# A change to a kernel

A Trainium2 kernel in Tile for eight cores. Each change is traced through the code before it is run; then its result is given, and at the end why.

## The reference

~~~python
import math
import jax, jax.numpy as jnp
from jax import lax
import numpy as np
D_MODEL = 1024
BATCH = 1
SEQ = 512
DEPTH = 1
D_MIX = D_MODEL
D_SSM = D_MIX // 2
D_FNO = D_MIX - D_SSM
SSM_GROUP = 16
N_SSM_GROUPS = D_SSM // SSM_GROUP
SSM_STATE = 64
N_FOURIER_GROUPS = 4
FOURIER_GROUP = D_FNO // N_FOURIER_GROUPS
DT_MIN = 1e-3
DT_MAX = 1e-1
PEER_HEADS = 8
PEER_NKEYS = 128
PEER_EXPERTS = PEER_NKEYS * PEER_NKEYS
PEER_TOPK = 16
PEER_QDIM = 256
PEER_HALF = PEER_QDIM // 2
PEER_BLOCK = 128
RMS_EPS = 1e-6
kernel_name = "hybrid_s5_fnet_peer_encoder_block"
def rmsnorm(x, g):
    xf = x.astype(jnp.float32)
    y = xf * lax.rsqrt(jnp.mean(xf * xf, axis=-1, keepdims=True) + RMS_EPS)
    return (y * g.astype(jnp.float32)).astype(x.dtype)
def _ssm_combine(e_i, e_j):
    a_i, b_i = e_i
    a_j, b_j = e_j
    return a_j * a_i, a_j * b_i + b_j
def s5_scan(u, a_re, a_im, log_step, b_re, b_im, c_re, c_im, reverse):
    f32 = jnp.float32
    lam = lax.complex(a_re.astype(f32), a_im.astype(f32))
    step = jnp.exp(log_step.astype(f32))[:, None]
    lam_bar = jnp.exp(lam * step)
    b = lax.complex(b_re.astype(f32), b_im.astype(f32))
    b_bar = ((lam_bar - 1.0) / lam)[..., None] * b
    c = lax.complex(c_re.astype(f32), c_im.astype(f32))
    bu = jnp.einsum("gpc,bsgc->bsgp", b_bar, u.astype(jnp.complex64))
    a = jnp.broadcast_to(lam_bar, (1, u.shape[1]) + lam_bar.shape)
    _, states = lax.associative_scan(_ssm_combine, (a, bu), axis=1, reverse=reverse)
    return jnp.einsum("gcp,bsgp->bsgc", c, states).real
def token_mixer(h, w_in, ssm_a_re, ssm_a_im, ssm_log_step, ssm_b_re, ssm_b_im,
                ssm_c_re, ssm_c_im, ssm_d, w_glu, w_fourier, w_out):
    bsz, seq, _ = h.shape
    f32 = jnp.float32
    z = h @ w_in
    u = z[..., :D_SSM].astype(f32).reshape(bsz, seq, N_SSM_GROUPS, SSM_GROUP)
    y = (s5_scan(u, ssm_a_re[0], ssm_a_im[0], ssm_log_step[0], ssm_b_re[0], ssm_b_im[0],
                 ssm_c_re[0], ssm_c_im[0], reverse=False)
         + s5_scan(u, ssm_a_re[1], ssm_a_im[1], ssm_log_step[1], ssm_b_re[1], ssm_b_im[1],
                   ssm_c_re[1], ssm_c_im[1], reverse=True)
         + ssm_d.astype(f32) * u)
    y = jax.nn.gelu(y.reshape(bsz, seq, D_SSM), approximate=False)
    y_ssm = (y * jax.nn.sigmoid(y @ w_glu.astype(f32))).astype(h.dtype)
    f = z[..., D_SSM:].astype(f32).reshape(bsz, seq, N_FOURIER_GROUPS, FOURIER_GROUP)
    f = jnp.fft.fft2(f, axes=(1, 3), norm="ortho").real.astype(h.dtype)
    y_fno = jnp.einsum("bsgc,gcd->bsgd", f, w_fourier).reshape(bsz, seq, D_FNO)
    return jnp.concatenate([y_ssm, y_fno], axis=-1) @ w_out
def peer_ffn(h, w_query, sub_keys, expert_u, expert_v):
    bsz, seq, d = h.shape
    tokens = h.reshape(-1, PEER_BLOCK, d)
    def block(xb):
        t = xb.shape[0]
        q = (xb @ w_query).reshape(t, PEER_HEADS, 2, PEER_HALF)
        scores = jnp.einsum("thpd,hpkd->thpk", q, sub_keys).astype(jnp.float32)
        s_val, s_idx = lax.top_k(scores, PEER_TOPK)
        cand = s_val[:, :, 0, :, None] + s_val[:, :, 1, None, :]
        cand_idx = s_idx[:, :, 0, :, None] * PEER_NKEYS + s_idx[:, :, 1, None, :]
        n_cand = PEER_TOPK * PEER_TOPK
        top_val, top_pos = lax.top_k(cand.reshape(t, PEER_HEADS, n_cand), PEER_TOPK)
        expert_idx = jnp.take_along_axis(cand_idx.reshape(t, PEER_HEADS, n_cand), top_pos, axis=-1)
        gate = jax.nn.softmax(top_val, axis=-1)
        u_sel = expert_u[expert_idx]
        v_sel = expert_v[expert_idx]
        pre = jnp.einsum("thkd,td->thk", u_sel, xb).astype(jnp.float32)
        act = (jax.nn.gelu(pre, approximate=False) * gate).astype(xb.dtype)
        return jnp.einsum("thk,thkd->td", act, v_sel)
    return lax.map(block, tokens).reshape(bsz, seq, d)
def setup_float32(seed: int = 0) -> dict:
    key = jax.random.key(0)
    ks = jax.random.split(key, 20)
    nrm = jax.random.normal
    G, P, Cg = N_SSM_GROUPS, SSM_STATE, SSM_GROUP
    n_idx = jnp.arange(P, dtype=jnp.float32)
    x = nrm(ks[0], (BATCH, SEQ, D_MODEL), jnp.float32)
    norm1_g = 1.0 + 0.02 * nrm(ks[1], (DEPTH, D_MODEL), jnp.float32)
    w_in = nrm(ks[2], (DEPTH, D_MODEL, D_MIX), jnp.float32) * D_MODEL ** -0.5
    ssm_a_re = -0.5 + 0.01 * nrm(ks[3], (DEPTH, 2, G, P), jnp.float32)
    ssm_a_im = math.pi * n_idx + 0.01 * nrm(ks[4], (DEPTH, 2, G, P), jnp.float32)
    ssm_log_step = jax.random.uniform(ks[5], (DEPTH, 2, G), jnp.float32,
                                      math.log(DT_MIN), math.log(DT_MAX))
    b_scale = (2.0 * Cg) ** -0.5
    ssm_b_re = nrm(ks[6], (DEPTH, 2, G, P, Cg), jnp.float32) * b_scale
    ssm_b_im = nrm(ks[7], (DEPTH, 2, G, P, Cg), jnp.float32) * b_scale
    c_scale = P ** -0.5
    ssm_c_re = nrm(ks[8], (DEPTH, 2, G, Cg, P), jnp.float32) * c_scale
    ssm_c_im = nrm(ks[9], (DEPTH, 2, G, Cg, P), jnp.float32) * c_scale
    ssm_d = nrm(ks[10], (DEPTH, G, Cg), jnp.float32)
    w_glu = nrm(ks[11], (DEPTH, D_SSM, D_SSM), jnp.float32) * D_SSM ** -0.5
    w_fourier = nrm(ks[12], (DEPTH, N_FOURIER_GROUPS, FOURIER_GROUP, FOURIER_GROUP),
                    jnp.float32) * FOURIER_GROUP ** -0.5
    w_out = nrm(ks[13], (DEPTH, D_MIX, D_MODEL), jnp.float32) * D_MIX ** -0.5
    norm2_g = 1.0 + 0.02 * nrm(ks[14], (DEPTH, D_MODEL), jnp.float32)
    w_query = nrm(ks[15], (DEPTH, D_MODEL, PEER_HEADS * PEER_QDIM), jnp.float32) * D_MODEL ** -0.5
    sub_keys = nrm(ks[16], (DEPTH, PEER_HEADS, 2, PEER_NKEYS, PEER_HALF), jnp.float32) * PEER_HALF ** -0.5
    expert_u = nrm(ks[17], (DEPTH, PEER_EXPERTS, D_MODEL), jnp.float32) * D_MODEL ** -0.5
    expert_v = nrm(ks[18], (DEPTH, PEER_EXPERTS, D_MODEL), jnp.float32) * PEER_HEADS ** -0.5
    final_g = 1.0 + 0.02 * nrm(ks[19], (D_MODEL,), jnp.float32)
    return {"x": x, "norm1_g": norm1_g, "w_in": w_in, "ssm_a_re": ssm_a_re,
            "ssm_a_im": ssm_a_im, "ssm_log_step": ssm_log_step, "ssm_b_re": ssm_b_re,
            "ssm_b_im": ssm_b_im, "ssm_c_re": ssm_c_re, "ssm_c_im": ssm_c_im,
            "ssm_d": ssm_d, "w_glu": w_glu, "w_fourier": w_fourier, "w_out": w_out,
            "norm2_g": norm2_g, "w_query": w_query, "sub_keys": sub_keys,
            "expert_u": expert_u, "expert_v": expert_v, "final_g": final_g}
def reference_float32(x, norm1_g, w_in, ssm_a_re, ssm_a_im, ssm_log_step, ssm_b_re, ssm_b_im,
              ssm_c_re, ssm_c_im, ssm_d, w_glu, w_fourier, w_out, norm2_g, w_query,
              sub_keys, expert_u, expert_v, final_g):
    for layer in range(DEPTH):
        h = rmsnorm(x, norm1_g[layer])
        x = x + token_mixer(h, w_in[layer], ssm_a_re[layer], ssm_a_im[layer],
                            ssm_log_step[layer], ssm_b_re[layer], ssm_b_im[layer],
                            ssm_c_re[layer], ssm_c_im[layer], ssm_d[layer], w_glu[layer],
                            w_fourier[layer], w_out[layer])
        h = rmsnorm(x, norm2_g[layer])
        x = x + peer_ffn(h, w_query[layer], sub_keys[layer], expert_u[layer], expert_v[layer])
    return rmsnorm(x, final_g)
_drawn_inputs = setup_float32
def setup_float32(seed=0):
    import zlib
    import numpy as np
    out = dict(_drawn_inputs(seed))
    spreads = {}
    factors = {'norm1_g': 2.806,
     'ssm_a_re': 64.0,
     'final_g': 8.041,
     'ssm_b_re': 2.685,
     'ssm_b_im': 2.727,
     'ssm_c_re': 2.715,
     'ssm_c_im': 2.677,
     'norm2_g': 4.136}
    for name, (base, spread) in spreads.items():
        noise = np.random.default_rng([zlib.crc32(name.encode()), seed]).standard_normal(out[name].shape)
        drawn = base * np.exp(spread * noise) if base else spread * noise
        out[name] = __import__('jax').numpy.asarray(drawn.astype(out[name].dtype))
    for name, factor in factors.items():
        out[name] = (out[name] * factor).astype(out[name].dtype)
    return out
def setup_inputs():
    return {k: jnp.asarray(v).astype(jnp.bfloat16) for k, v in setup_float32(0).items()}
def reference(**inputs):
    out = reference_float32(**{k: v.astype(jnp.float32) for k, v in inputs.items()})
    return jax.tree.map(lambda v: v.astype(jnp.bfloat16), out)
~~~

## The kernel

This version passes the check below. Parts that the changes do not touch are left out, as marked.

~~~python
import math
import ml_dtypes
import numpy as np
import concourse.bass as bass
from concourse import mybir
A = mybir.AluOpType
AF = mybir.ActivationFunctionType
BF = mybir.dt.bfloat16
F32 = mybir.dt.float32
U32 = mybir.dt.uint32
ET = mybir.EngineType
U16 = mybir.dt.uint16
PSUM = bass.MemoryType.PSUM
G8 = [list(range(8))]
ALL8 = ("core_a", "core_b", "hbm")
MAGIC = 12582912.0
NEG = -3.0e38
SEGS = [(0, 1, 16), (1, 1, 8), (2, 2, 5), (4, 4, 3), (8, 8, 1)]
NCAND = sum(n * m for _, n, m in SEGS)
def input_shard_spec():
    return {
        "ssm_a_re": (None, None, ALL8, None),
# ... lines 23 to 34 left out
    }
def _consts():
    bf = ml_dtypes.bfloat16
    n = np.arange(128)
    cc = np.cos(2 * np.pi * np.outer(n, n) / 128) / 16
    sc = np.sin(2 * np.pi * np.outer(n, n) / 128) / 16
    ew = np.zeros((128, 240))
    ew[np.arange(16), 112 + np.arange(16)] = 1.0
    e4 = (n[None, :] % 4 == n[:, None]).astype(np.float32)
    cbf = np.concatenate([np.eye(128), cc, sc, ew, e4], axis=1).astype(bf)
    tab = np.zeros((128, 4, 2, 257))
    s = np.arange(257)
    for lo in range(2):
        for tau in range(4):
            t = np.arange(64) * 8 + 2 * tau + lo
            ang = 2 * np.pi * (np.outer(t, s) % 512) / 512
            tab[lo * 64:(lo + 1) * 64, tau, 0] = np.cos(ang) / 16
            tab[lo * 64:(lo + 1) * 64, tau, 1] = -np.sin(ang) / 16
    tab = tab.astype(bf)
    kidx = np.zeros((4, 82))
    torder = np.array([0, 2, 4, 6, 1, 3, 5, 7])
    for d in range(2):
        for q in range(2):
            k = np.arange(9) if d == 0 else 8 - np.arange(9)
            w = 7 - torder if d == 0 else torder
            kidx[d * 2 + q] = np.concatenate([k, w, [1], 8 * np.arange(64)])
    kidx = np.broadcast_to(kidx.reshape(1, -1), (128, 328))
    pm = (n[:, None] % 64 == n[None, :] % 64) / 1024.0
    bo = (n[:, None] // 4 == n[None, :] // 4) / 1024.0
    cf = np.concatenate([pm, bo[:, :64]], axis=1).astype(np.float32)
    return cbf, tab, cf, kidx.astype(bf)
def kernel(tc, ins, outs):
    nc = tc.nc
    V, P, S, T = nc.vector, nc.gpsimd, nc.scalar, nc.tensor
    cbf_np, tab_np, cf_np, ck_np = _consts()
    cbf_d = nc.inline_tensor(cbf_np, name="c_bf")
    tab_d = nc.inline_tensor(tab_np, name="c_tab")
    cf_d = nc.inline_tensor(cf_np, name="c_f")
    ck_d = nc.inline_tensor(ck_np, name="c_k")
    x = ins["x"][0]
    out = outs[0][0]
    SIZE = {BF: 2, F32: 4, U32: 4}
    def bc(ap, dim, shape):
        return ap.unsqueeze(dim).to_broadcast(shape)
    def pe_t(o, i, idn):
        T.transpose(o, i, idn)
    with (
# ... lines 82 to 84 left out
        tc.tile_pool(name="ps", bufs=2, space=PSUM) as pp,
        tc.tile_pool(name="dr", bufs=1, space=bass.MemoryType.DRAM) as dp,
        tc.manual_schedule(engines={ET.PE, ET.Activation, ET.DVE, ET.Pool}),
    ):
        def ps_tp():
            return pp.tile([128, 1024], BF, name="tp", tag="tp")
        def ps_mm():
            return pp.tile([128, 512], F32, name="mm", tag="mm")
        def ps_acc(dt=F32):
            return pp.tile([128, 512 if dt == F32 else 1024], dt, name="acc", tag="acc", bufs=4)
        def warm(n):
            w_ = ps_acc()
            for _ in range(n):
                T.matmul(w_[:, 0:512], lhsT=ident, rhs=cbf[:, 0:512], start=True, stop=True)
        class Region:
            def __init__(self, off, size):
                self.off, self.end = off, off + size
                self.cur = off
            def tile(self, name, shape, dt=F32):
                n = SIZE[dt]
                for d in shape[1:]:
                    n *= d
                n = (n + 31) // 32 * 32
                assert self.cur + n <= self.end, (name, self.cur + n - self.end)
                t_ = sp.tile(shape, dt, name=name, offset=self.cur)
                self.cur += n
                return t_
            def sub(self, size):
                r = Region(self.cur, size)
                self.cur += size
                assert self.cur <= self.end
                return r
            def again(self):
                return Region(self.off, self.end - self.off)
        class Exchange:
            def __init__(self, outs_, n=1):
                self.cm = tc.collective(replica_groups=G8, shared_outs=[o[:] for o in outs_], sems=n)
                self.cc, self.outs, self.n = self.cm.__enter__(), outs_, []
            def send(self, dst, src, **kw):
                self.n.append(self.cc.remote_dma_broadcast_einops(
                    dst, src, remote_sem=self.cc.sems[len(self.n)], **kw))
            def close(self):
                for sem, n, o in zip(self.cc.sems, self.n, self.outs):
                    self.cc.wait_inc(sem, n, acquire=[o[:]])
                self.cm.__exit__(None, None, None)
        mem = Region(0, 207 * 1024 + 864)
        K = 1024
        cbf = mem.tile("cbf", [128, 752], BF)
        cf = mem.tile("cf", [128, 192])
        ck = mem.tile("ck", [128, 328], BF)
        ident = cbf[:, 0:128]
        ut_off = mem.cur
        UT = mem.tile("UT", [128, 8, 2048], BF)
        h2T = mem.tile("h2T", [128, 8, 64], BF)
        x2 = mem.tile("x2", [128, 512])
        gfin = mem.tile("gfin", [64, 256], BF)
        mhalf = mem.tile("mhalf", [128, 4])
        kiota = mem.tile("kiota", [128, 128], U32)
        rH, rV, rU, rQ, rS, rW, rG, rT, rX = (
            mem.sub(8 * K), mem.sub(32 * K), mem.sub(32 * K), mem.sub(36 * K), mem.sub(5 * K),
            mem.sub(16 * K), mem.sub(8 * K), mem.sub(8 * K), mem.sub(8 * K))
        rM = mem
        x2d = dp.tile([64, 1024], F32, name="x2d")
        bm = rH.tile("bm", [128, 4, 2, 2, 128], BF)
        cm = rH.tile("cm", [128, 4, 2, 2, 128], BF)
        xT = rV.tile("xT", [128, 4, 8, 128], BF)
        win_s = rV.tile("win_s", [128, 8, 64], BF)
        win_f = rV.tile("win_f", [128, 8, 128], BF)
        winT = rV.tile("winT", [128, 1024], BF)
        W = rV.tile("W", [128, 8, 192], BF)
        rWt = rV.sub(4 * 2304)
        wtmp = [rWt.tile(f"w{i}", [128, 4, 9, 16]) for i in range(4)]
        wc = rV.tile("wc", [128, 4, 2, 8, 16], BF)
        rVa = rV.sub(4 * K + 640)
        rVc = rQ.again()
        U = [rU.tile(f"U{i}", [128, 4, 1024], BF) for i in range(4)]
        wq = rS.tile("wq", [128, 8, 256], BF)
        sk = rS.tile("sk", [128, 2, 128], BF)
        skT = rS.tile("skT", [128, 2, 128], BF)
        wout = rW.tile("wout", [128, 8, 1024], BF)
        wglu = rG.tile("wglu", [64, 8, 512], BF)
        tab = rT.tile("tab", [128, 4, 2, 257], BF)
        mixT = rT.tile("mixT", [128, 8, 64], BF)
        x_sb = rX.tile("x_sb", [128, 4, 1024], BF)
        xown = rM.tile("xown", [128, 512], BF)
        rMr = rM.sub(3 * K + 512)
        rMt = rM.sub(2 * K)
        lsr = rM.tile("lsr", [128, 4], BF)
        are = rM.tile("are", [128, 4], BF)
        aim = rM.tile("aim", [128, 4], BF)
        br = rM.tile("br", [128, 2, 4, 16], BF)
        cl = rM.tile("cl", [128, 2, 2, 64], BF)
        dv = rM.tile("dv", [128, 4], BF)
        grow = rM.tile("grow", [16, 128], BF)
        g12 = rM.tile("g12", [128, 16], BF)
        g1, g2 = g12[:, 0:8], g12[:, 8:16]
        gf4 = rM.tile("gf4", [4, 256], BF)
        wf_raw = rM.tile("wf_raw", [128, 64], BF)
        ztab = rM.tile("ztab", [128, 2])
        for g in range(2):
            src = ins["ssm_log_step"][0].rearrange("d (q g) -> g d q", g=2)[g]
            (nc.scalar, nc.sync)[g].dma_start(
                out=lsr[g * 64:(g + 1) * 64, :].rearrange("p (d q) -> p d q", d=2),
                in_=bc(src, 0, [64, 2, 2]),
            )
        for eng, t_, nm in ((nc.sync, aim, "ssm_a_im"), (nc.gpsimd, are, "ssm_a_re")):
            eng.dma_start(
                out=t_[:].rearrange("p (d q) -> p d q", d=2),
# ... lines 193 to 198 left out
        for ri, nm in ((0, "ssm_b_re"), (1, "ssm_b_im")):
# ... lines 200 to 202 left out
            )
        ex1 = Exchange([mixT])
        xv = x.rearrange("(c tau lo) d -> lo c tau d", tau=4, lo=2)
        def load_x(th_):
            for lo in range(2):
                nc.sync.dma_start(out=x_sb[lo * 64:(lo + 1) * 64, 2 * th_:2 * th_ + 2, :],
                                  in_=xv[lo][:, 2 * th_:2 * th_ + 2, :])
        nc.sync.dma_start(out=cbf[:], in_=cbf_d[:])
        load_x(0)
        for i, nm in enumerate(("norm1_g", "norm2_g")):
            nc.sync.dma_start(out=grow[8 * i:8 * i + 8, :], in_=ins[nm][0].rearrange("(a p) -> a p", p=128))
        pid = nc.sync.partition_id()
        w_in = ins["w_in"][0].rearrange("(a p) c -> p a c", p=128)
        gpair = nc.s_assert_within((pid >> 1) * 128 + 512, 512, 896,
                                   skip_runtime_bounds_check_because="pid < 8")
        nc.sync.dma_start(out=win_f[:], in_=w_in[:, :, bass.ds(gpair, 128)])
        nc.sync.dma_start(out=wf_raw[:], in_=ins["w_fourier"][0, 0])
        nc.sync.dma_start(out=win_s[:], in_=w_in[:, :, bass.ds(pid * 64, 64)])
# ... lines 221 to 228 left out
        def after(dma, inst):
            tc.add_manual_dep(dma.ins, inst.ins.name,
                              mybir.DependencyInfo(mybir.DependencyClass.Sync, mybir.DependencyReason.DATA),
                              reason="keeps the DMA queues free for an exchange")
        def load_u(b, inst=None, i0=0, i1=4):
            for i in range(i0, i1):
                d_ = nc.sync.dma_start(out=U[b][:, i, :], in_=ue[b, i])
                if inst is not None:
                    after(d_, inst)
# ... lines 238 to 251 left out
        def ut(n):
            e, x = n // 2 * 2, n % 2
            tpu_ = ps_acc(BF)
            for a in range(4):
                for i in range(2):
                    pe_t(tpu_[:, (a * 2 + i) * 128:(a * 2 + i + 1) * 128],
                         U[e // 4][:, e % 4 + i, (x * 4 + a) * 128:(x * 4 + a + 1) * 128], ident)
            return lambda evac: evac(out=UT[:, 4 * x:4 * x + 4, e * 128:(e + 2) * 128], in_=tpu_[:].rearrange("p (a k) -> p a k", a=4))
        P.memset(mhalf[:], -0.5)
        epst = rM.tile("epst", [128, 1])
        P.memset(epst[:], 1e-6)
        st = rM.tile("st", [128, 4, 2, 64], BF)
# ... lines 264 to 266 left out
        step = rM.tile("step", [128, 4])
        ar = rM.tile("ar", [128, 4])
        at = rM.tile("at", [128, 4])
        den = rM.tile("den", [128, 2, 4])
        tm = rM.tile("tm", [128, 4])
        ari = rM.tile("ari", [128, 2, 4])
        kix = ck[:].rearrange("p (a k) -> p a k", a=4)
        mag = rM.tile("mag", [128, 4, 20])
        S.activation(step[:], lsr[:], AF.Exp)
        V.tensor_tensor(out=ar[:], in0=are[:], in1=step[:], op=A.mult)
        V.tensor_tensor(out=mag[:], in0=bc(ar[:], 2, [128, 4, 20]), in1=kix[:, :, 0:20], op=A.mult)
        V.scalar_tensor_tensor(out=at[:], in0=aim[:], scalar=1.0 / (2 * math.pi), in1=step[:],
                               op0=A.mult, op1=A.mult)
        S.activation(mag[:], mag[:], AF.Exp)
        S.activation(ztab[:, 1:2], ztab[:, 0:1], AF.Sin)
        def trig(reg, lo_, n):
            an = reg.tile(f"an{n}", [128, 2, 4, n])
            rnd = reg.tile(f"rnd{n}", [128, 2, 4, n])
            return (
                lambda e: e.tensor_tensor(out=an[:, 0], in0=bc(at[:], 2, [128, 4, n]),
                                          in1=kix[:, :, lo_:lo_ + n], op=A.mult),
                lambda e: e.tensor_scalar(out=an[:, 1], in0=an[:, 0], scalar1=0.25, scalar2=None, op0=A.add),
                lambda e: e.tensor_scalar(out=rnd[:], in0=an[:], scalar1=MAGIC, scalar2=MAGIC, op0=A.add,
                                          op1=A.subtract),
                lambda e: e.tensor_tensor(out=an[:], in0=an[:], in1=rnd[:], op=A.subtract),
                lambda dst: S.activation(dst[:], an[:], AF.Sin, scale=6.2831845),
            )
        trs = rM.tile("trs", [128, 2, 4, 18])
        trr = rMr.tile("trr", [128, 2, 4, 64])
# ... lines 296 to 300 left out
        V.tensor_tensor(out=den[:, 0], in0=are[:], in1=are[:], op=A.mult)
        V.tensor_tensor(out=tm[:], in0=aim[:], in1=aim[:], op=A.mult)
        ts_[1](V)
        V.tensor_tensor(out=den[:, 0], in0=den[:, 0], in1=tm[:], op=A.add)
# ... lines 305 to 308 left out
        V.tensor_tensor(out=ari[:, 0], in0=are[:], in1=den[:, 0], op=A.mult)
        V.tensor_tensor(out=ari[:, 1], in0=aim[:], in1=den[:, 0], op=A.mult)
        ss = rM.tile("ss", [128, 4])
        rst = rM.tile("rst", [128, 4])
        junk = rMt.again().tile("junk", [128, 1024], BF)
        def xt(tau, tpx):
            for a in range(8):
                pe_t(tpx[:, a * 128:(a + 1) * 128], x_sb[:, tau, a * 128:(a + 1) * 128], ident)
            return lambda e: e(out=xT[:, tau].rearrange("p a t -> p (a t)"), in_=tpx[:])
        def sq(tau):
            S.activation(junk[:], x_sb[:, tau, :], AF.Square, accum_out=ss[:, tau:tau + 1])
# ... lines 320 to 325 left out
        cw = rM.tile("cw", [128, 128], BF)
# ... lines 327 to 333 left out
        S.copy(out=cw[:], in_=cw_ps[:, 0:128])
        S.copy(out=winT[:, 0:512], in_=tpw[0][:, 0:512])
        xev0(S.copy)
        xev1(S.copy)
        pw = rM.tile("pw", [128, 2, 4, 18])
        npw = rM.tile("npw", [128, 2, 4, 9])
        V.tensor_tensor(out=pw[:, 1], in0=mag[:, :, 0:18], in1=trs[:, 0], op=A.mult)
        V.tensor_tensor(out=pw[:, 0], in0=mag[:, :, 0:18], in1=trs[:, 1], op=A.mult)
        t1 = rM.tile("t1", [128, 4, 4])
        cc_ = rM.tile("cc_", [128, 3, 4])
        V.tensor_tensor(out=t1[:, 1], in0=pw[:, 1, :, 17], in1=ari[:, 1], op=A.mult)
        V.tensor_tensor(out=t1[:, 3], in0=pw[:, 1, :, 17], in1=ari[:, 0], op=A.mult)
        V.scalar_tensor_tensor(out=t1[:, 0], in0=pw[:, 0, :, 17], scalar=-1.0, in1=ari[:, 0], op0=A.add, op1=A.mult)
        V.scalar_tensor_tensor(out=t1[:, 2], in0=pw[:, 0, :, 17], scalar=-1.0, in1=ari[:, 1], op0=A.add, op1=A.mult)
        V.tensor_tensor(out=cc_[:, 0], in0=t1[:, 0], in1=t1[:, 1], op=A.add)
        V.tensor_tensor(out=cc_[:, 2], in0=t1[:, 3], in1=t1[:, 2], op=A.subtract)
        V.tensor_tensor(out=cc_[:, 1], in0=t1[:, 2], in1=t1[:, 3], op=A.subtract)
        bb = rM.tile("bb", [128, 2, 4, 16])
        tb = rM.tile("tb", [128, 2, 4, 16])
        V.tensor_tensor(out=bb[:], in0=br[:], in1=cc_[:, 0].unsqueeze(1).unsqueeze(3).to_broadcast([128, 2, 4, 16]),
                        op=A.mult)
        V.tensor_tensor(out=tb[:], in0=br[:, ::-1], in1=bc(cc_[:, 1:3], 3, [128, 2, 4, 16]), op=A.mult)
        V.tensor_scalar(out=npw[:], in0=pw[:, :, :, 0:9], scalar1=-1.0, scalar2=None, op0=A.mult)
        V.tensor_tensor(out=bb[:], in0=bb[:], in1=tb[:], op=A.add)
        def outer(eng, o, scal, mat, n):
            eng.tensor_tensor(
                out=o, in0=bc(scal, 3, [128, 4, n, 16]), in1=bc(mat, 2, [128, 4, n, 16]), op=A.mult
            )
# ... lines 362 to 366 left out
        V.tensor_copy(out=g12[:], in_=tpg[:, 0:16])
        P.tensor_tensor(out=W[:, :, 0:64], in0=win_s[:], in1=bc(g1, 2, [128, 8, 64]), op=A.mult)
        V.tensor_copy(out=winT[:, 512:1024], in_=tpw[1][:, 0:512])
# ... lines 370 to 374 left out
        V.tensor_tensor(out=wc[:, :, 0], in0=w1, in1=w2, op=A.subtract)
        tr_[2](V)
        V.tensor_copy(out=cl[:, :, 1, :], in_=cl[:, :, 0, :])
# ... lines 378 to 385 left out
        xev2(V.tensor_copy)
        rVb = rVa.again()
        csel = rVb.tile("csel", [128, 2, 4, 16])
        for g in range(2):
# ... lines 390 to 393 left out
            )
        V.tensor_tensor(out=wc[:, :, 1], in0=w3, in1=w4, op=A.add)
        xev3(V.tensor_copy)
        sq(2)
        sq(3)
        V.tensor_scalar(out=rst[:], in0=ss[:], scalar1=1.0 / 1024, scalar2=1e-6, op0=A.mult, op1=A.add)
        clm = rVb.tile("clm", [128, 4, 2, 9, 16], BF)
        rV2 = Region(rQ.off + 8 * K, 9 * K)
        v1, v2, v3, v4 = [rV2.tile(f"v{i}", [128, 4, 9, 16]) for i in range(4)]
        outer(P, v3[:], npw[:, 1], csel[:, 0], 9)
        P.tensor_tensor(out=rst[:], in0=rst[:], in1=mhalf[:], op=A.pow)
        outer(P, v4[:], npw[:, 0], csel[:, 1], 9)
        P.tensor_tensor(out=clm[:, :, 1], in0=v3[:], in1=v4[:], op=A.add)
        tr_[3](V)
        zs = rM.tile("zs", [128, 2, 2, 4, 16], BF)
        zc = rM.tile("zc", [128, 4, 128], BF)
        zps = [ps_mm(), ps_mm()]
        def z(tau):
            zp = zps[tau // 2][:, (tau % 2) * 192:(tau % 2) * 192 + 192]
            for a in range(8):
                T.matmul(zp, lhsT=xT[:, tau, a, :], rhs=W[:, a, :], start=a == 0, stop=a == 7)
        def zev(tau):
            zp = zps[tau // 2][:, (tau % 2) * 192:(tau % 2) * 192 + 192]
            V.tensor_scalar(out=zs[:, :, :, tau, :], in0=zp[:, 0:64].rearrange("p (q g c) -> p q g c", q=2, g=2),
                            scalar1=rst[:, tau:tau + 1], scalar2=None, op0=A.mult)
        def zcev(tau):
            zp = zps[tau // 2][:, (tau % 2) * 192:(tau % 2) * 192 + 192]
            S.activation(zc[:, tau, :], zp[:, 64:192], AF.Copy, scale=rst[:, tau:tau + 1])
        def bmt(g):
            tpp = ps_tp()
            sl = slice(g * 64, (g + 1) * 64)
            for i in range(16):
                dq, ri, lo = i // 4, (i // 2) % 2, i % 2
                pe_t(tpp[sl, i * 64:(i + 1) * 64],
                     wc[sl, dq, ri, lo * 4:lo * 4 + 4, :].rearrange("p t c -> p (t c)"), ident[sl, sl])
            src = tpp[sl, :].rearrange("p (a k) -> p a k", k=64)
            dst = bm[sl, :, :, :, sl].rearrange("p a r l k -> p (a r l) k")
            S.copy(out=dst, in_=src)
        z(0)
        z(1)
# ... lines 434 to 446 left out
        S.activation(ztab[:, 1:2], ztab[:, 0:1], AF.Gelu)
        ut(0)(S.copy)
        cosr = trr[:, 1]
        sinr = trr[:, 0]
        rXa = rX.again()
        p1, p2, ws, rbc = [rXa.tile(nm, [128, 4, 2, 64]) for nm in ("p1", "p2", "ws", "rbc")]
        tpu = ps_tp()
# ... lines 454 to 456 left out
        uT = rM.tile("uT", [128, 2, 2, 64], BF)
        V.tensor_copy(out=uT[:].rearrange("p q l c -> p (q l c)"), in_=tpu[:, 0:256])
        P.tensor_tensor(out=clm[:, :, 0], in0=v1[:], in1=v2[:], op=A.subtract)
        P.tensor_copy(out=rbc[:].rearrange("p a r n -> p a (r n)"), in_=bc(mag[:, :, 19], 2, [128, 4, 128]))
        P.memset(rbc[:, :, :, 0:1], 0.0)
        bbh = rM.tile("bbh", [128, 2, 4, 16], BF)
        V.tensor_copy(out=bbh[:], in_=bb[:])
        dgd = rM.tile("dgd", [128, 2, 16], BF)
        for g in range(2):
            d64, d16 = slice(g * 64, g * 64 + 64), slice(g * 64, g * 64 + 16)
            V.tensor_tensor(out=dgd[d64], in0=bc(ident[d64, d16], 1, [64, 2, 16]),
                            in1=bc(dv[d64].rearrange("p (q g) -> p g q", g=2)[:, g], 2, [64, 2, 16]), op=A.mult)
        zn = rM.tile("zn", [128, 4, 64], BF)
        V.tensor_scalar(out=zn[:], in0=zc[:, :, 64:128], scalar1=-1.0, scalar2=None, op0=A.mult)
        xps = ps_mm()
        for d in range(2):
            for q in range(2):
                for ri in range(2):
                    dq = 2 * d + q
                    o = xps[:, (dq * 2 + ri) * 64:(dq * 2 + ri) * 64 + 64]
                    for lo in range(2):
                        r = uT[:, q, lo, :] if d == 0 else uT[:, q, lo, ::-1]
                        T.matmul(o, lhsT=bm[:, dq, ri, lo, :], rhs=r, start=lo == 0, stop=lo == 1)
        fps = ps_mm()
        def four(tau):
            for cs in range(2):
                T.matmul(fps[64:128, 0:257], lhsT=zc[:, tau, cs * 64:(cs + 1) * 64], rhs=tab[:, tau, cs, :],
                         start=tau == 0 and cs == 0, stop=False)
                T.matmul(fps[64:128, 257:512], lhsT=zn[:, tau, :] if cs else zc[:, tau, 0:64],
                         rhs=tab[:, tau, cs, 255:0:-1], start=False, stop=tau == 3 and cs == 1)
        four(0)
        kps = [ps_acc(), ps_acc()]
        for g in range(4):
            q, g2_ = g % 2, g // 2
# ... lines 491 to 493 left out
            def lh(d, ri):
                return bbh[sl, ri, 2 * d + q, :]
            def rh(d, ri, k0, k1):
                return clm[sl, 2 * d + q, ri, k0:k1, :].rearrange("p k c -> p (k c)")
            o = kps[g2_][0:16, q * 256:q * 256 + 240]
            for ri in range(2):
# ... lines 500 to 502 left out
            d16 = slice(g2_ * 64, g2_ * 64 + 16)
            T.matmul(o[:, 112:128], lhsT=ident[sl, d16], rhs=dgd[sl, q, :], start=True, stop=False)
            for ri in range(2):
                T.matmul(o[:, 112:128], lhsT=lh(0, ri), rhs=rh(0, ri, 0, 1), start=False, stop=False)
                T.matmul(o[:, 112:128], lhsT=lh(1, ri), rhs=rh(1, ri, 8, 9), start=False, stop=ri == 1)
        kb = rVb.tile("kb", [16, 4, 240], BF)
        for g in range(2):
            S.copy(out=kb[:, 2 * g:2 * g + 2], in_=kps[g][0:16, :].rearrange("p (q l) -> p q l", q=2)[:, :, 0:240])
            if g == 0:
                ut1(S.copy)
        for g in range(2):
            for d in range(2):
                k0 = 1 - d
                P.tensor_copy(
                    cm[g * 64:(g + 1) * 64, 2 * d:2 * d + 2, :, g, :],
                    clm[g * 64:(g + 1) * 64, 2 * d:2 * d + 2, :, k0:k0 + 8, :].rearrange(
                        "p q r k c -> p q r (k c)"))
        rWm = rWt.again()
        ysb = rWm.tile("ysb", [64, 8, 4, 16], BF)
        mix = rWm.tile("mix", [128, 8, 64], BF)
        tt_ = rMt.again().tile("tt_", [128, 2, 2, 2, 128], BF)
        tps = [ps_acc(), ps_acc()]
        for g in range(2):
            for q in range(2):
                for lo in range(2):
                    col = (lo * 2 + g) * 128
                    for tau in range(4):
                        blk = g * 4 + tau
                        w0 = (7 - 2 * tau - lo) * 16
                        T.matmul(tps[q][:, col:col + 128],
                                 lhsT=cbf[0:16, 384 + 112 - blk * 16:384 + 240 - blk * 16],
                                 rhs=kb[:, 2 * g + q, w0:w0 + 128],
                                 start=tau == 0, stop=tau == 3)
        for q in range(2):
            S.copy(out=tt_[:, q].rearrange("p l g k -> p (l g k)"), in_=tps[q][:])
        xv4 = xps[:].rearrange("p (a r n) -> p a r n", a=4, r=2)
        cosb = bc(cosr, 2, [128, 4, 2, 64])
        V.tensor_tensor(out=p1[:], in0=xv4, in1=cosb, op=A.mult)
        V.tensor_tensor(out=p2[:, :, 0, :], in0=xv4[:, :, 1, :], in1=sinr, op=A.mult)
        V.scalar_tensor_tensor(out=p2[:, :, 1, :], in0=xv4[:, :, 0, :], scalar=-1.0, in1=sinr,
                               op0=A.mult, op1=A.mult)
        V.tensor_tensor(out=p1[:], in0=p1[:], in1=p2[:], op=A.add)
        V.tensor_tensor_scan(out=ws[:].rearrange("p a r n -> p (a r n)"),
                             data0=rbc[:].rearrange("p a r n -> p (a r n)"),
                             data1=p1[:].rearrange("p a r n -> p (a r n)"),
                             initial=0.0, op0=A.mult, op1=A.add)
        q1 = p1
        q2 = p2
        V.tensor_tensor(out=q1[:], in0=ws[:], in1=cosb, op=A.mult)
        V.scalar_tensor_tensor(out=q2[:, :, 0, :], in0=ws[:, :, 1, :], scalar=-1.0, in1=sinr,
                               op0=A.mult, op1=A.mult)
        P.tensor_tensor(out=q2[:, :, 1, :], in0=ws[:, :, 0, :], in1=sinr, op=A.mult)
        V.tensor_tensor(out=st[:, 0:2, :, 1:64].rearrange("p a r n -> p (a r) n"),
                        in0=q1[:, 0:2, :, 0:63].rearrange("p a r n -> p (a r) n"),
                        in1=q2[:, 0:2, :, 0:63].rearrange("p a r n -> p (a r) n"), op=A.add)
        V.tensor_tensor(out=st[:, 2:4, :, 62::-1].rearrange("p a r n -> p (a r) n"),
                        in0=q1[:, 2:4, :, 0:63].rearrange("p a r n -> p (a r) n"),
                        in1=q2[:, 2:4, :, 0:63].rearrange("p a r n -> p (a r) n"), op=A.add)
# ... lines 561 to 582 left out
        S.copy(out=mixv[:, :, :, 0:4], in_=tpy[0][0:64, 0:256].rearrange("p (t s c) -> p s c t", t=4, s=8))
# ... lines 584 to 588 left out
        h2x = [rHa.tile(f"h2x{i}", [128, 8, 4, 64], BF) for i in range(2)]
        def h2a(a):
            return h2x[a % 4 // 2][:, :, a // 4 * 2 + a % 2, :]
# ... lines 592 to 595 left out
        after(nc.sync.dma_start(out=wq[:], in_=ins["w_query"][0].rearrange("(a p) c -> p a c", p=128)), e1dep)
        after(nc.sync.dma_start(out=sk[:], in_=ins["sub_keys"][0, 0].rearrange("b k d -> k b d")), e1dep)
# ... lines 598 to 601 left out
        sg = rMr2.tile("sg", [128, 4, 64], BF)
        y2 = rMr2.tile("y2", [128, 4, 64], BF)
        f2 = rMr2.tile("f2", [128, 4, 64], BF)
# ... lines 605 to 614 left out
        V.tensor_scalar(out=sg[:], in0=sg[:], scalar1=0.5, scalar2=0.5, op0=A.mult, op1=A.add)
        V.tensor_tensor(out=y2[:], in0=sg[:], in1=y2[:], op=A.mult)
        ops = [ps_mm(), ps_acc()]
        def proj(src, c0, nh):
            for j in range(4):
                for dh in range(2):
                    n0 = dh * 512 + nh * 256
                    T.matmul(ops[nh][dh * 64:(dh + 1) * 64, 0:256], lhsT=src[:, j, :],
                             rhs=wout[:, c0 + j, n0:n0 + 256], start=c0 + j == 4, stop=c0 + j == 3)
# ... lines 624 to 627 left out
        s2 = rM.tile("s2", [128, 2])
        jk2 = rMr2.tile("jk2", [128, 512], BF)
# ... lines 630 to 637 left out
        r2 = rM.tile("r2", [128, 1])
        V.tensor_scalar(out=r2[:], in0=sps[:, 0:1], scalar1=1e-6, scalar2=None, op0=A.add)
# ... lines 640 to 642 left out
        h2n = rMr2.tile("h2n", [128, 512], BF)
        h2Tv = h2T[:].rearrange("p (i h j) t -> p i h j t", i=2, h=2)
        V.tensor_scalar(out=h2n[:], in0=x2[:], scalar1=r2[:], scalar2=None, op0=A.mult)
# ... lines 646 to 658 left out
        KT = rLt.tile("KT", [128, 3, 64], BF)
# ... lines 660 to 664 left out
        Vs = Region(rV.off, 32 * K).tile("Vs", [128, 16, 1024], BF)
# ... lines 666 to 671 left out
        V.tensor_copy(out=skT[:].rearrange("p b k -> p (b k)"), in_=tps_[:, 0:256])
        gfp = ps_mm()
        T.matmul(gfp[0:64, 0:256], lhsT=cbf[0:4, 624:688], rhs=gf4[:], start=True, stop=True)
        S.copy(out=gfin[:], in_=gfp[0:64, 0:256])
        qT = rX.again().tile("qT", [128, 2, 512], BF)
# ... lines 677 to 683 left out
        V.tensor_copy(out=qT[:, 0, :], in_=qps[0][:])
        S.copy(out=qT[:, 1, :], in_=qps[1][:])
# ... lines 686 to 692 left out
        iot = rS.again().tile("iot", [128, 128, 16], BF)
# ... lines 694 to 696 left out
        ga = rUa.tile("ga", [128, 16, 512], BF)
        def pre_mm(e):
            pps = ps_acc() if e in (4, 5) else ps_mm()
            for a in range(8):
                T.matmul(pps[:].rearrange("p (r t) -> p r t", r=8), lhsT=UT[:, a, e * 128:(e + 1) * 128],
                         rhs=h2a(a), start=a == 0, stop=a == 7)
            return lambda: S.activation(ga[:, e, :], pps[:], AF.Gelu)
        def pre(e):
            pre_mm(e)()
        def lt(name, shape, dt=F32):
            return rLt.tile(name, shape, dt)
        E = lt("E", [128, 8, 128])
        M = lt("M", [128, 4, 2, 16])
        E2 = lt("E2", [128, 8, 128])
        for half in range(2):
            V.scalar_tensor_tensor(
# ... lines 713 to 715 left out
                op0=A.bitwise_and, op1=A.bitwise_or)
        def top16(n, dst, src, tmp, low):
            for i in range(n):
                V.max(dst(i)[:, 0:8], src(i))
            for i in range(n):
                V.match_replace(tmp(i), dst(i)[:, 0:8], src(i), low)
            for i in range(n):
                V.max(dst(i)[:, 8:16], tmp(i))
# ... lines 724 to 728 left out
        C = lt("C", [128, 4, NCAND])
        C2 = lt("C2", [128, 4, NCAND])
        PL = lt("PL", [128, 4, NCAND], U32)
        V.tensor_scalar(out=iu[:], in0=M[:, :, 0, :].bitcast(U32), scalar1=127, scalar2=22,
                        op0=A.bitwise_and, op1=A.logical_shift_left)
        V.tensor_scalar(out=ju[:], in0=M[:, :, 1, :].bitcast(U32), scalar1=127, scalar2=15,
                        op0=A.bitwise_and, op1=A.logical_shift_left)
        V.tensor_scalar(out=iu[:], in0=iu[:], scalar1=1 << 29, scalar2=None, op0=A.bitwise_or)
# ... lines 737 to 746 left out
        TT = lt("TT", [128, 4, 16])
# ... lines 748 to 753 left out
        V.tensor_tensor(out=dd[:], in0=C[:], in1=TT[:, :, 0:1].to_broadcast(cs_), op=A.subtract)
# ... lines 755 to 761 left out
        V.tensor_tensor(out=mk[:], in0=C[:], in1=TT[:, :, 15:16].to_broadcast(cs_), op=A.is_ge)
        V.tensor_tensor(out=dn[:], in0=th[:], in1=mk[:], op=A.mult)
        Z = lt("Z", [128, 4])
        V.tensor_reduce(out=Z[:], in_=dn[:], axis=mybir.AxisListType.X, op=A.add)
        V.reciprocal(Z[:], Z[:])
        gb = lt("gb", cs_, BF)
        V.tensor_tensor(out=gb[:], in0=dn[:], in1=bc(Z[:], 2, cs_), op=A.mult)
        gu = lt("gu", cs_, U32)
        V.tensor_copy(out=gu[:], in_=gb[:].bitcast(U16))
        V.tensor_tensor(out=PL[:], in0=PL[:], in1=gu[:], op=A.bitwise_or)
        PM = lt("PM", cs_)
        V.tensor_tensor(out=PM[:], in0=PL[:].bitcast(F32), in1=mk[:], op=A.mult)
        L = lt("L", [128, 4, 16])
# ... lines 775 to 786 left out
        KL = lt("KL", [16, 8, 3, 64], BF)
# ... lines 788 to 802 left out
        act = rUa.tile("act", [128, 4, 16, 128], BF)
        rQa = rQ.again()
        rXb = rX.again()
        ob2 = [lt("ob0", [128, 128, 16], BF), lt("ob1", [128, 128, 16], BF)]
        oa = rX.again().tile("oa", [128, 128, 16], BF)
        og = [Region(rX.off + 4 * K, 4 * K).tile("og0", [128, 128, 16], BF), rQa.tile("og1", [128, 128, 16], BF)]
        shp = [128, 128, 16]
        gr = [rQa.tile(f"gr{k}", [128, 8, 256], BF) for k in range(4)]
        exg = Exchange([gr[0]])
        gs_ = [rQa.tile(f"gs{k}", [128, 128, 16], BF) for k in range(4)]
        def hot(k):
            ob = ob2[k % 2]
            ts = slice(k * 16, (k + 1) * 16)
            V.tensor_tensor(out=ob[:], in0=bc(KT[:, 1, ts], 1, shp), in1=iot[:], op=A.is_equal)
            V.tensor_tensor(out=oa[:], in0=bc(KT[:, 0, ts], 1, shp), in1=iot[:], op=A.is_equal)
            V.tensor_tensor(out=og[k % 2][:], in0=oa[:], in1=bc(KT[:, 2, ts], 1, shp), op=A.mult)
        def gmm(k, half):
            ob = ob2[k % 2]
            for t4 in (half, 2 + half):
                if t4 < 2:
                    gp = ps_acc()[:].rearrange("p (t i) -> p t i", t=4)
                else:
                    gp = pp.tile([128, 4, 128], F32, name="gp", tag="tp")[:]
                for t in range(4):
                    T.matmul(gp[:, t, :], lhsT=ob[:, :, t4 * 4 + t], rhs=og[k % 2][:, :, t4 * 4 + t],
                             start=True, stop=True)
                S.copy(out=gs_[k][:, :, t4 * 4:t4 * 4 + 4], in_=gp.rearrange("p t i -> p i t"))
        def gsend(k):
            nonlocal exg
            exg.send(gr[k][:], gs_[k][:].rearrange("p (s i) t -> p s (i t)", s=8), rearrange="R p S f -> S p R f")
            exg.close()
            if k < 3:
                exg = Exchange([gr[k + 1]])
        def gate_mul(k, e4):
            es = slice(e4 * 4, e4 * 4 + 4)
            V.tensor_tensor(
                out=act[:, k, es].rearrange("p i (r t) -> p i r t", r=8),
                in0=ga[:, es].rearrange("p i (r t) -> p i r t", r=8)[:, :, :, k * 16:(k + 1) * 16],
                in1=gr[k][:].rearrange("p r (i t) -> p i r t", i=16)[:, es], op=A.mult)
        def gates(k):
            gmm(k, 0)
            gmm(k, 1)
            gsend(k)
# ... lines 846 to 859 left out
        for k in range(4):
            for e4 in range(4):
                gate_mul(k, e4)
        rR = rMr.again()
        rE = Region(ut_off, 32 * K)
        parts = [rE.tile(f"part{k}", [128, 1024], BF) for k in range(4)]
        fo_all = [rE.tile(f"fo{k}", [64, 8, 256], BF) for k in range(4)]
        x2f = rE.tile("x2f", [64, 4, 256])
        rF = [rE.sub(1600), rE.sub(1600)]
        red = [rR.tile(f"red{k}", [64, 256], BF) for k in range(4)]
        nc.sync.dma_start(out=x2f[:], in_=x2d[:].rearrange("(k h) (a n) -> (h a) k n", h=16, n=256))
        def vmm(k, vps, e0, e1):
            for e in range(e0, e1):
                for dh in range(2):
                    T.matmul(vps[dh][:], lhsT=act[:, k, e, :],
                             rhs=Vs[:, e, dh * 512:(dh + 1) * 512], start=e == 0, stop=e == 15)
        def reduce_out(k, vps):
            part = parts[k]
            S.copy(out=part[:, 0:512], in_=vps[0][:])
            V.tensor_copy(out=part[:, 512:1024], in_=vps[1][:])
            with tc.collective(replica_groups=G8, shared_outs=[red[k][:]], shared_ins=[part[:]], sems=1) as cc:
                (sem,) = cc.sems
                n = cc.remote_dma_broadcast_einops(
                    red[k][:], part[:], remote_sem=sem, reduce="R (S h) (a n) -> S (h a) n",
                    op=A.add, sizes={"h": 16, "a": 4})
                cc.wait_inc(sem, n, acquire=[red[k][:]], acquire_for_writing=[part[:]])
        def final(k):
            sm = rF[k % 2].again()
            xo = sm.tile(f"xo{k}", [64, 256], F32)
            s3 = sm.tile(f"s3{k}", [64, 1], F32)
            r3 = sm.tile(f"r3{k}", [64, 1], F32)
            fo = sm.tile(f"fo_{k}", [64, 256], BF)
            V.tensor_tensor(out=xo[:], in0=x2f[:, k, :], in1=red[k][:], op=A.add)
            V.scalar_tensor_tensor(out=fo[:], in0=xo[:], scalar=1.0, in1=xo[:], op0=A.mult, op1=A.mult,
                                   accum_out=s3[:])
            fps_ = ps_mm()
            T.matmul(fps_[0:64, 0:1], lhsT=cf[0:64, 128:192], rhs=s3[:], start=True, stop=True)
            S.activation(r3[:], fps_[0:64, 0:1], AF.Sqrt, bias=epst[0:64, :])
            V.reciprocal(r3[:], r3[:])
            V.scalar_tensor_tensor(out=fo[:], in0=xo[:], scalar=r3[:], in1=gfin[:], op0=A.mult, op1=A.mult)
            ag.send(fo_all[k][:], fo[:], repeat="R p f -> S p R f")
            ag.close()
            nc.sync.dma_start(
                out=out.rearrange("(r k h) (a n) -> k (h a) r n", r=8, k=4, n=256)[k], in_=fo_all[k][:])
        S.activation(ztab[:, 1:2], ztab[:, 0:1], AF.Sqrt)
        for k in range(4):
            vps = [ps_acc(), ps_acc()]
            vmm(k, vps, 0, 11)
            if k:
                final(k - 1)
            vmm(k, vps, 11, 16)
            reduce_out(k, vps)
            ag = Exchange([fo_all[k]])
        final(3)
~~~

## The check

Each version is built for the chip and then run in the instruction-level simulator with its race detector on. The run must end, and the outputs must be finite and agree with the reference within bounds. A version can fail by a data race, a semaphore race, a deadlock, NaN or inf, wrong values, a read of memory that it has not written, or a refusal by the build. The simulator fills memory that was never written with NaN and refuses most reads of bytes that still belong to an earlier tile. Tile gives a tile its slot at its first write; tiles of one tag take their slots in the order in which the code first writes them, while other ready work may be reordered; a deadlock over slots is found when the kernel is built.

## Change 1, to the kernel above

~~~diff
--- before.py
+++ after.py
@@ -41,7 +41,9 @@
     ew = np.zeros((128, 240))
     ew[np.arange(16), 112 + np.arange(16)] = 1.0
     e4 = (n[None, :] % 4 == n[:, None]).astype(np.float32)
-    cbf = np.concatenate([np.eye(128), cc, sc, ew, e4], axis=1).astype(bf)
+    rs = np.zeros((128, 68))
+    rs[n, 3 + n % 16 * 4] = 1.0
+    cbf = np.concatenate([np.eye(128), cc, sc, ew, e4, rs], axis=1).astype(bf)
     tab = np.zeros((128, 4, 2, 257))
     s = np.arange(257)
     for lo in range(2):
@@ -61,7 +63,7 @@
     kidx = np.broadcast_to(kidx.reshape(1, -1), (128, 328))
     pm = (n[:, None] % 64 == n[None, :] % 64) / 1024.0
     bo = (n[:, None] // 4 == n[None, :] // 4) / 1024.0
-    cf = np.concatenate([pm, bo[:, :64]], axis=1).astype(np.float32)
+    cf = np.concatenate([pm, bo], axis=1).astype(np.float32)
     return cbf, tab, cf, kidx.astype(bf)
 def kernel(tc, ins, outs):
     nc = tc.nc
@@ -129,8 +131,8 @@
                 self.cm.__exit__(None, None, None)
         mem = Region(0, 207 * 1024 + 864)
         K = 1024
-        cbf = mem.tile("cbf", [128, 752], BF)
-        cf = mem.tile("cf", [128, 192])
+        cbf = mem.tile("cbf", [128, 820], BF)
+        cf = mem.tile("cf", [128, 256])
         ck = mem.tile("ck", [128, 328], BF)
         ident = cbf[:, 0:128]
         ut_off = mem.cur
@@ -466,7 +468,7 @@
             d64, d16 = slice(g * 64, g * 64 + 64), slice(g * 64, g * 64 + 16)
             V.tensor_tensor(out=dgd[d64], in0=bc(ident[d64, d16], 1, [64, 2, 16]),
                             in1=bc(dv[d64].rearrange("p (q g) -> p g q", g=2)[:, g], 2, [64, 2, 16]), op=A.mult)
-        zn = rM.tile("zn", [128, 4, 64], BF)
+        zn = rT.tile("zn", [128, 4, 64], BF)
         V.tensor_scalar(out=zn[:], in0=zc[:, :, 64:128], scalar1=-1.0, scalar2=None, op0=A.mult)
         xps = ps_mm()
         for d in range(2):
@@ -883,31 +885,72 @@
                     red[k][:], part[:], remote_sem=sem, reduce="R (S h) (a n) -> S (h a) n",
                     op=A.add, sizes={"h": 16, "a": 4})
                 cc.wait_inc(sem, n, acquire=[red[k][:]], acquire_for_writing=[part[:]])
-        def final(k):
+        def final(k, src):
             sm = rF[k % 2].again()
             xo = sm.tile(f"xo{k}", [64, 256], F32)
-            s3 = sm.tile(f"s3{k}", [64, 1], F32)
             r3 = sm.tile(f"r3{k}", [64, 1], F32)
             fo = sm.tile(f"fo_{k}", [64, 256], BF)
-            V.tensor_tensor(out=xo[:], in0=x2f[:, k, :], in1=red[k][:], op=A.add)
+            xadd = V.tensor_tensor(out=xo[:], in0=x2f[:, k, :], in1=src, op=A.add)
             V.scalar_tensor_tensor(out=fo[:], in0=xo[:], scalar=1.0, in1=xo[:], op0=A.mult, op1=A.mult,
-                                   accum_out=s3[:])
+                                   accum_out=s3s[k][0:64, :])
             fps_ = ps_mm()
-            T.matmul(fps_[0:64, 0:1], lhsT=cf[0:64, 128:192], rhs=s3[:], start=True, stop=True)
+            T.matmul(fps_[:, 0:1], lhsT=cf[:, 128:256], rhs=s3s[k][:], start=True, stop=True)
             S.activation(r3[:], fps_[0:64, 0:1], AF.Sqrt, bias=epst[0:64, :])
             V.reciprocal(r3[:], r3[:])
             V.scalar_tensor_tensor(out=fo[:], in0=xo[:], scalar=r3[:], in1=gfin[:], op0=A.mult, op1=A.mult)
-            ag.send(fo_all[k][:], fo[:], repeat="R p f -> S p R f")
-            ag.close()
-            nc.sync.dma_start(
+            return fo, xadd
+        def store(k):
+            return nc.sync.dma_start(
                 out=out.rearrange("(r k h) (a n) -> k (h a) r n", r=8, k=4, n=256)[k], in_=fo_all[k][:])
         S.activation(ztab[:, 1:2], ztab[:, 0:1], AF.Sqrt)
+        s3s = [rR.tile(f"s3{k}", [128, 1], F32) for k in range(4)]
         for k in range(4):
+            V.memset(s3s[k][:], 0.0)
+        for k in range(3):
             vps = [ps_acc(), ps_acc()]
             vmm(k, vps, 0, 11)
             if k:
-                final(k - 1)
+                fo, _ = final(k - 1, red[k - 1][:])
+                ag.send(fo_all[k - 1][:], fo[:], repeat="R p f -> S p R f")
+                ag.close()
+                store(k - 1)
             vmm(k, vps, 11, 16)
             reduce_out(k, vps)
-            ag = Exchange([fo_all[k]])
-        final(3)
+            if k < 2:
+                ag = Exchange([fo_all[k]])
+        rHr = rH.again()
+        rv = [rHr.tile("rv0", [128, 768], BF), rHr.tile("rv1", [128, 256], BF)]
+        ex3 = Exchange([rv[0], fo_all[2], rv[1]], 3)
+        part = parts[3]
+        vps = [ps_acc(), ps_acc(), ps_mm()]
+        cols = [(0, 512), (512, 768), (768, 1024)]
+        def vcol(q, e0, e1):
+            c0, c1 = cols[q]
+            for e in range(e0, e1):
+                T.matmul(vps[q][:, 0:c1 - c0], lhsT=act[:, 3, e, :], rhs=Vs[:, e, c0:c1],
+                         start=e == 0, stop=e == 15)
+        def vout(q, cp):
+            cp(out=part[:, cols[q][0]:cols[q][1]], in_=vps[q][:, 0:cols[q][1] - cols[q][0]])
+        vcol(0, 0, 16)
+        vout(0, S.copy)
+        vcol(1, 0, 6)
+        fo, _ = final(2, red[2][:])
+        vcol(1, 6, 16)
+        vout(1, S.copy)
+        vcol(2, 0, 16)
+        vout(2, V.tensor_copy)
+        a2a = dict(rearrange="R (S h) f -> S (R h) f", sizes={"S": 8})
+        ex3.send(rv[0][:], part[:, 0:768], **a2a)
+        ex3.send(fo_all[2][:], fo[:], repeat="R p f -> S p R f")
+        ex3.send(rv[1][:], part[:, 768:1024], **a2a)
+        ex3.close()
+        ag = Exchange([fo_all[3]])
+        yps_ = ps_acc()
+        for a in range(4):
+            T.matmul(yps_[0:64, 0:256], lhsT=cbf[:, 755 - a:819 - a],
+                     rhs=rv[0][:, a * 256:(a + 1) * 256] if a < 3 else rv[1][:], start=a == 0, stop=a == 3)
+        fo, xadd = final(3, yps_[0:64, 0:256])
+        after(store(2), xadd)
+        ag.send(fo_all[3][:], fo[:], repeat="R p f -> S p R f")
+        ag.close()
+        store(3)
~~~

### Trace

1. The hunks in order.
 - `_consts`: `rs` [128, 68] is appended to `cbf`. `cf` now takes the full `bo`.
 - Tiles: `cbf` becomes [128, 820] and `cf` [128, 256].
 - `zn` moves from `rM` to `rT`.
 - `final(k, src)`: the sum tiles are now `s3s[k]` [128, 1] in `rR`. The matmul covers 128 rows, and the sends move out to the caller.
 - Loop: only k = 0..2 remain in it.
 - Tail: `rv` in `rH`, `ex3` with three semaphores, column-wise matmuls in two "acc" tiles and one "mm" tile, an on-chip sum into `yps_`, a delayed `store(2)`, and a last `ag`.

2. Do the constants match their tiles? `cbf` is 3·128 + 240 + 128 = 752 columns, plus 68 = 820. `cf` is 128 + 128 = 256. Older slices such as `cbf[0:4, 624:688]` keep their positions because the new part is appended.

3. Space, in bytes. `cbf` was 1504 and becomes 1640, padded to 1664 (+160). `cf` goes from 768 to 1024 (+256). `zn` takes 4·64·2 = 512 out of `rM`. From that point the cursor in `mem` is 96 lower than before, so its final value fits if the old one did. `rT` holds `tab` 4112→4128, `mixT` 1024 and `zn` 512, in all 5664 of 8192. Hidden tiles in `rT` cannot be seen. Every shift is a multiple of 32.

4. Can `zn` in `rT` collide with a live neighbour? It follows `mixT`, which remote cores write through `ex1`, but its bytes are after `mixT`'s. It is written by `V.tensor_scalar(out=zn[:]...` before `four` reads it. No printed line reuses those bytes in between.

5. Are rows 64..127 of `s3s` defined? `V.memset(s3s[k][:], 0.0)` covers all 128 rows, then `accum_out=s3s[k][0:64, :]` fills the lower half. Both are on DVE before the matmul in program order, and Tile tracks the accesses. The matmul has K = 128, M = 128, N = 1. `bo` is block-diagonal in groups of four, so row j ≤ 63 sums only its own four entries, as before. Space in `rR`: `red` 4·512 = 2048, plus 4·32 = 2176 of 3584.

6. `rF[k % 2]`: xo 1024 + r3 32 + fo 512 = 1568 of 1600. `final(2)` uses half 0, whose previous `fo_0` was sent at k = 1. `final(3)` uses half 1, so `fo_2`, sent by `ex3`, is not overwritten.

7. Are the collectives nested wrongly? k = 0: `reduce_out(0)`, then `ag` opens on `fo_all[0]`. k = 1: `final(0)`, send, close, store, `reduce_out(1)`, open on `fo_all[1]`. k = 2: close that, store(1), `reduce_out(2)`, and `if k < 2` opens nothing. `ex3` then opens alone, closes, and `ag` opens on `fo_all[3]`. Each is closed before the next.

8. `ex3` semaphores. Sends go in the order rv[0], fo_all[2], rv[1]. `self.cc.sems[len(self.n)]` is evaluated before the append, since arguments are computed inside the call, giving 0, 1, 2. `close` zips `sems`, `n` and `outs` in that order, so each wait acquires the right buffer. Each semaphore has one stream of increments. This follows the Trainium skill's DMA advice of one semaphore per in-flight slot.

9. Does the layout agree with the sum? `part` rows are (S h) with S = 8, h = 16. `"R (S h) f -> S (R h) f"` puts sender R's 16 rows at partitions 16R..16R+15. Shapes: rv[0] [128, 768] from columns 0:768, rv[1] [128, 256] from 768:1024. All 128 partitions are covered by the eight senders.
 The weights `cbf[:, 755 - a:819 - a]` are `rs` columns 3−a+j. A one is at 3 + 4·(n % 16), hence j = 4h + a.
 - a = 0: columns 755:819, j = 4h.
 - a = 1: 754:818, j = 4h + 1.
 - a = 3: 752:816, j = 4h + 3, maximum 63.
 Output row (h a) is the sum over R of the 256-column piece a. Each a leaves the other rows with an added zero. This equals `"R (S h) (a n) -> S (h a) n"` with addition, the sum now left in fp32 in `yps_`. Operand types are bf16 by bf16, N = 256, one bank, start at a = 0 and stop at a = 3.

10. Was `rv` memory free? `rH` last held `h2x`, 2·4096 bytes, read by `h2a` in `pre_mm`. Those feed `ga`, which `gate_mul` consumes, before this code in PE program order. Remote cores could write early, but `ex3` declares `shared_outs`, just as `gr` and `red` are declared over recycled regions. `rv` takes 1536 + 512 of 8192. The later read of `rv` follows `ex3.close()` with its acquires.

11. Is the sent data written? `vout(0)` fills 0:512, `vout(1)` 512:768, `vout(2)` 768:1024, all before the sends. `part` and `fo_2` are never rewritten, so late local reads are harmless. `fo` at the send is still the result of `final(2)`.

12. PSUM slots. "acc" has four. Pairs for k = 0, 1, 2 rotate; `vps[0]` and `vps[1]` of the tail reuse k = 1's pair, evacuated in `reduce_out(1)`. `yps_` takes one of k = 2's, already copied. For "mm", two slots: first writes are `fps_` of final(1), `fps_` of final(2), then `vps[2]`, though its `ps_mm()` call precedes final(2). `vps[2]` needs final(1)'s slot, read long before by the Sqrt. `fps_` of final(3) needs final(2)'s. No cycle follows.

13. An accumulation group stays open in `vps[1]` while final(2)'s matmul issues. Is it cleared? The skill's PSUM page limits the clearing to one bank × quadrants; `fps_` is in another bank, so `vps[1]` keeps its bits. `vps[1][:, 0:256]` sees e = 0 start and e = 15 stop across the split 0..5, 6..15.

14. `xadd` has one PSUM input, `yps_[0:64, 0:256]`, and one SBUF input `x2f`, both at partition 0. That is legal, with only one PSUM tensor.

15. Does `after(store(2), xadd)` cycle? The DMA waits on xadd; xadd waits on `yps_`, which waits on `ex3`. None of these needs store(2). If the following send shares the SP queue, it waits for xadd too, and it already needs `fo` from after xadd. `fo_all[2]` is acquired by `ex3.close()` and never rewritten.

16. Does PE stall against other cores? In the tail, final(2) waits for red[2], whose senders had all issued in their own `reduce_out(2)`, before anything of `ex3`. Every core runs the same order, so no circular wait shows.

17. Weighing: no fault found. The riskiest access is the remote write into `rv` over `h2x`'s bytes; `Exchange([rv[0], fo_all[2], rv[1]], 3)` and `ex3.close()` close it. The remaining doubt is how the builder treats the partition-splitting `rearrange` and three waits in one collective. The forecast is a pass.

Verdict before the run: it passes the check (chance of passing: 79 in 100).

### Result

The version passed the check.

## Why change 1 passed

A near version gave wrong values:

~~~text
AssertionError: relative error 4.005443e-01 > 2e-2
assert 0.40054431229543824 < 0.02
~~~

From that version to this one:

~~~diff
--- before.py
+++ after.py
@@ -42,6 +42,6 @@
     ew[np.arange(16), 112 + np.arange(16)] = 1.0
     e4 = (n[None, :] % 4 == n[:, None]).astype(np.float32)
-    rs = np.zeros((128, 112))
-    rs[n, 48 + n % 16] = 1.0
+    rs = np.zeros((128, 68))
+    rs[n, 3 + n % 16 * 4] = 1.0
     cbf = np.concatenate([np.eye(128), cc, sc, ew, e4, rs], axis=1).astype(bf)
     tab = np.zeros((128, 4, 2, 257))
@@ -132,5 +132,5 @@
         mem = Region(0, 207 * 1024 + 864)
         K = 1024
-        cbf = mem.tile("cbf", [128, 864], BF)
+        cbf = mem.tile("cbf", [128, 820], BF)
         cf = mem.tile("cf", [128, 256])
         ck = mem.tile("ck", [128, 328], BF)
@@ -948,5 +948,5 @@
         yps_ = ps_acc()
         for a in range(4):
-            T.matmul(yps_[0:64, 0:256], lhsT=cbf[:, 800 - a * 16:864 - a * 16],
+            T.matmul(yps_[0:64, 0:256], lhsT=cbf[:, 755 - a:819 - a],
                      rhs=rv[0][:, a * 256:(a + 1) * 256] if a < 3 else rv[1][:], start=a == 0, stop=a == 3)
         fo, xadd = final(3, yps_[0:64, 0:256])
~~~

The easiest place to break was the row order of the on-chip sum for the last slab. `rv` holds sender R's 16 rows at partitions 16R to 16R+15, so partition n carries row h = n % 16. `final(3, yps_[0:64, 0:256])` adds `x2f`, which is loaded as "(h a) k n". `gfin` repeats every four rows through `e4`, `bo` sums rows n // 4, and `store` writes "(h a)". Row j must therefore be 4h + a.

`rs[n, 3 + n % 16 * 4] = 1.0` with `lhsT=cbf[:, 755 - a:819 - a]` gives exactly that. The slice starts at `rs` column 3 - a, so the one lands at j = 4h + a, from 0 to 63.

The near version put the one at column 48 + h and began its slice at `rs` column 48 - 16a, giving j = h + 16a. The two orders agree only where h = 5a, in 4 of 64 rows. The other 60 got another row's residual and, in general, the wrong mean-square group and gain. Both maps are legal and finite, so only the comparison shows it: `relative error 4.005443e-01 > 2e-2`. The message names no line; those that differ are the constant, its width and the slice. The deciding rule comes from the code.

The trace in hindsight. Step 9 decided it: it derived j = 4h + a and matched it to "(h a)".

Step 16 is false in "whose senders had all issued": a broadcast with `reduce=` is a read, in which each receiver pulls its slice from all eight cores' `part`, and the semaphore counts the peers' reads of this core's `part`. The absence of a circular wait still holds.

Step 8 is inexact in "one stream of increments": each push adds to the semaphore of every receiver, so all eight senders count on one semaphore. The arrangement is still sound, because later readers of a buffer wait for the full total of its own send.

Step 10 rested partly on left-out lines: the definition of `rHa` and the calls that run `pre_mm` for each `e` are not printed, so "last held" could not be fully checked. The byte totals in steps 3, 5, 6 and 10 recount correctly.

The pass settles step 17's doubt about the rearranging sends and three `wait_inc` calls in one collective, for the build and simulator only.

To carry over. When an on-chip matmul replaces a reduction that also reorders rows, compute the output row of each one in the selection matrix and compare it with the row order of every operand that meets the result.
